# A change to a kernel

A Trainium2 kernel in raw Bass. Each change is traced through the code before it is run; then its result is given, and at the end why.

## The inputs

From the reference program:

~~~python
D_MODEL = 2048
BATCH = 1
SEQ = 256
DEPTH = 1
CHUNK = 64
Q_BLOCK = 128
HEAD_DIM = 128
N_HEADS = 4
BRANCH_W = N_HEADS * HEAD_DIM
N_BRANCH = 3
LEFT_CHUNKS = 8
BAND = (LEFT_CHUNKS + 1) * CHUNK
MAX_REL = 128
N_REL = 2 * MAX_REL + 1
QKVG_COLS = N_BRANCH * 4 * BRANCH_W
IN_COLS = QKVG_COLS + N_HEADS + N_BRANCH * D_MODEL
EPS = 1e-6
NEG = -1e30
CTX_LEN = 256
GRID_W = 64
N_DIR = 2
MIX_WIDTH = D_MODEL
GLA_HEADS = 4
GLA_WIDTH = MIX_WIDTH // 2
GLA_DV = GLA_WIDTH // GLA_HEADS
GLA_DK = GLA_DV // 2
GLA_LR = 16
GLA_NORMALIZER = 16.0
MLSTM_HEADS = 4
MLSTM_WIDTH = MIX_WIDTH - GLA_WIDTH
MLSTM_DV = MLSTM_WIDTH // MLSTM_HEADS
MLSTM_DK = MLSTM_DV // 2
D_FF = 128 * ((8 * D_MODEL // 3 + 127) // 128)
CONV_K = 3
PROJ_SIZES = (GLA_HEADS * GLA_DK, GLA_HEADS * GLA_DK, GLA_WIDTH, GLA_WIDTH, GLA_LR,
              MLSTM_HEADS * MLSTM_DK, MLSTM_HEADS * MLSTM_DK, MLSTM_WIDTH, MLSTM_WIDTH,
              N_DIR * 2 * MLSTM_HEADS)
PROJ_WIDTH = sum(PROJ_SIZES)
def setup_inputs(seed=0):
    out = dict(first_inputs(seed))
    for name, value in second_inputs(seed + 1).items():
        if name != "x":
            out[name + "_2"] = value
    return out
def setup_inputs(seed=0):
    import zlib
    import numpy as np
    out = dict(_drawn_inputs(seed))
    spreads = {}
    factors = {'norm_g': 5.242,
     'b_f': 51.096,
     'b_gate': 8.0,
     'qk_norm_g': 8.0,
     'b_mod_2': 18.256,
     'gla_g_norm_2': 26.152,
     'mlstm_g_norm_2': 200.0,
     'conv_b_2': 64.0,
     'ctx_2': 4.028,
     'c_ctx_2': 3.323,
     'g_norm1_2': 6.475,
     'g_norm2_2': 8.0,
     'gla_w_lr_2': 3.074,
     'gla_b_lr_2': 8.0}
    for name, (base, spread) in spreads.items():
        noise = np.random.default_rng([zlib.crc32(name.encode()), seed]).standard_normal(out[name].shape)
        drawn = base * np.exp(spread * noise) if base else spread * noise
        out[name] = __import__('jax').numpy.asarray(drawn.astype(out[name].dtype))
    for name, factor in factors.items():
        out[name] = (out[name] * factor).astype(out[name].dtype)
    return out
~~~

## The kernel

This version passes the check below. Parts that the changes do not touch are left out, as marked.

~~~python
import concourse.bass as bass
from concourse import mybir
import numpy as np
F32 = mybir.dt.float32
F32R = mybir.dt.float32r
I32 = mybir.dt.int32
ROOT_BITS = 0x5F3759DF
ALU = mybir.AluOpType
ACT = mybir.ActivationFunctionType
AX_X = mybir.AxisListType.X
P = 128
T = 256
RT = T // P
D = 2048
KC = D // P
NBLK = 512
UK = 2
SLOTS = 4
BU = KC // UK
HD = 128
HEADS = 4
BW = HEADS * HD
# ... lines 23 to 29 left out
FCH = FF // P
GDV = 256
NORMALIZER = 16.0
DC = D // NBLK
# ... lines 34 to 43 left out
U_FFN = U_OUT2 + DC * BU
FB = 22
U_DOWN = U_FFN + FB * BU
DU = (FCH + 1) // UK
# ... lines 48 to 110 left out
PE_MODS = 8
SUMS = 8
SUM_W = 2 * NBLK
PAIR_SUMS = (2, 3)
def mod_places():
    after, loads, copies = {}, {}, {}
# ... lines 117 to 154 left out
def build(nc, a):
# ... lines 156 to 164 left out
    cs = at("cs", [P, KC, 32], F32, 93.5)
    mrow = at("mrow", [P, NBLK], F32, 95.5)
    mraw = at("mraw", [P, SLOTS, UK, NBLK], F32, 97.5)
    x_sb = at("x_sb", [P, RT, D], F32, 113.5)
# ... lines 169 to 179 left out
    sg = at("sg", [P, RT, NBLK], F32, 193.5)
# ... lines 181 to 190 left out
    gbias = at("gbias", [P, 1], F32, 206.5)
    stat = at("stat", [P, 64], F32, 206.625)
# ... lines 193 to 202 left out
    xres = at("xres", [P, RT, D], F32, 161.5)
# ... lines 204 to 233 left out
    gtb = at("gtb", [P, D], F32, 129.5)
    gtr = at("gtr", [2, D], F32, 137.5)
    tmp_dn = at("tmp_dn", [P, RT, NBLK], F32, 191.5)
# ... lines 237 to 245 left out
    x2_sb = at("x2_sb", [P, RT, D], F32, 48)
    squares = at("squares", [P, RT, NBLK], F32, 195.5)
    gt2b = at("gt2b", [P, D], F32, 64)
    gfin = at("gfin", [P, D], F32, 72)
# ... lines 250 to 253 left out
    gemm_ps = nc.alloc_psum_tensor("gemm_ps", [P, 2, RT, NBLK], F32)
    ps = nc.alloc_psum_tensor("ps", [P, 4, NBLK], F32)
    pA, pB, pC, pD = (ps[:, i] for i in range(4))
# ... lines 257 to 263 left out
    def S(name):
        if name not in sems:
            sems[name] = nc.alloc_semaphore(name)
        return sems[name]
# ... lines 268 to 275 left out
    evac_act, evac_dve = S("evac_act"), S("evac_dve")
# ... lines 277 to 284 left out
    xv = a["x"].rearrange("o (r p) d -> p (o r) d", p=P)
    QKVG_COLS = NBR * 4 * BW
    GATE0 = QKVG_COLS + HEADS
    with nc.Block() as block:
        @block.sync
        def _(sp):
            def unit(q, slot, src):
                if not (isinstance(q, int) and q == 0):
                    sp.wait_ge(lo_done, 4 * q + slot + 1 - SLOTS)
                sp.dma_start(raw[:, slot, 0:src.shape[1], 0:src.shape[2]], src).then_inc(raw_in[slot], 16)
            def mod_unit(m, i):
                if not (isinstance(m, int) and 2 * m + i // SLOTS == 0):
                    sp.wait_ge(mod_used, BU * m + i + 1 - SLOTS)
                sp.dma_start(mraw[:, i % SLOTS], w_mod[:, UK * i:UK * i + UK, bass.ds(m * NBLK, NBLK)]).then_inc(mod_in[i % SLOTS], 16)
            def sum_unit(n, j):
                if isinstance(n, int) and 16 * n + j < SLOTS:
                    sp.wait_ge(mod_used, BU * (PE_MODS - 1) + 4 + j + 1)
                else:
                    sp.wait_ge(sum_used, 16 * n + j + 1 - SLOTS)
                src = w_mod[:, j, bass.ds(PE_MODS * NBLK + n * SUM_W, SUM_W)]
                sp.dma_start(mraw[:, j % SLOTS].rearrange("p k c -> p (k c)"), src).then_inc(mod_in[j % SLOTS], 16)
# ... lines 306 to 311 left out
            def fetches(block):
                def of(i):
                    for unit_of in MOD_LOADS.get((block, i), ()):
                        mod_unit(unit_of // BU, unit_of % BU)
# ... lines 316 to 321 stand in the diff
            sp.dma_start(vrows[48:52, :], a["qk_norm_g"].rearrange("o g p -> (o g) p")).then_inc(S("vec_in"), 16)
            sp.dma_start(vrows[52:54, :], a["gla_g_norm_2"].rearrange("o (j p) -> (o j) p", p=P)).then_inc(S("vec_in"), 16)
            sp.dma_start(vrows[54:56, :], a["mlstm_g_norm_2"].rearrange("o (j p) -> (o j) p", p=P)).then_inc(S("vec_in"), 16)
# ... lines 325 to 332 stand in the diff
                unit(i // SLOTS, i % SLOTS, w_in[:, UK * i:UK * i + UK, 0:NBLK])
            sp.dma_start(fl[:, 0, 0:HEADS], a["b_f"][0].partition_broadcast(P)).then_inc(S("wf_in"), 16)
            sp.wait_ge(S("wf_zero"), 1)
            sp.dma_start(wf[:, :, 0:HEADS], w_in[:, :, QKVG_COLS:GATE0]).then_inc(S("wf_in"), 16)
            sp.wait_ge(S("rel_ext"), 1)
            sp.dma_start(ext_d, rel_ext).then_inc(S("rel_out"), 16)
# ... lines 339 to 341 left out
            sp.wait_ge(S("rel_out"), 16)
            diagonals = bass.AP(tensor=ext_d.tensor, offset=1, ap=[[1, P], [384, HEADS], [1, T]])
            sp.dma_start(relb[:], diagonals).then_inc(S("rel_in"), 16)
# ... lines 345 to 347 left out
            for g in range(DC):
                if g:
                    sp.wait_ge(brow_set, g)
                sp.dma_start(bsrc[:, :], bg[0, g * NBLK:(g + 1) * NBLK].partition_broadcast(2)).then_inc(brow_in, 16)
# ... lines 352 to 356 left out
            with sp.Fori(0, DC // 2) as n:
                for c2 in range(2):
                    c = 2 * n + c2
                    for j in range(2):
                        sp.wait_ge(brow_set, DC + 2 * c + j)
                        sp.dma_start(bsrc[:, :], bg[0, bass.ds((j + 1) * D + c * NBLK, NBLK)].partition_broadcast(2)).then_inc(brow_in, 16)
# ... lines 363 to 381 left out
            def ffn_units(q, f, n):
                for i in range(BU):
                    slot = i % SLOTS
                    sp.wait_ge(lo_done, 4 * q + i + 1 - SLOTS)
                    dst = raw[:, slot, :, 0:2 * n].rearrange("p k (s c) -> p k s c", s=2)
                    for s in range(2):
                        sp.dma_start(dst[:, :, s], w_up2[:, UK * i:UK * i + UK, s, bass.ds(f, n)]).then_inc(raw_in[slot], 16)
            with sp.Fori(0, FB - 1) as i:
                ffn_units(U_FFN // SLOTS + 2 * i, T * i, T)
            ffn_units(U_FFN // SLOTS + 2 * (FB - 1), T * (FB - 1), P)
            with sp.Fori(0, DC // 2) as i:
                for k in range(2):
                    for u in range(DU):
                        s = DU * k + u
                        q = U_DOWN // SLOTS + 2 * DU // SLOTS * i + s // SLOTS
# ... lines 397 to 404 stand in the diff
        def _(pool):
            with pool.Fori(0, PE_MODS) as m:
                pool.wait_ge(mod_evac, m + 1)
                for g in range(4):
                    pool.dma_start(mod_d[g, :, bass.ds(m * NBLK, NBLK)], mrow[32 * g:32 * g + 2, :]).then_inc(mod_out, 16)
                pool.wait_ge(mod_out, 64 * (m + 1))
            def sum_store(lo, hi):
                for n in range(lo, hi):
                    pool.wait_ge(mod_evac, PE_MODS + n + 1)
                    for half in range(2):
                        col = PE_MODS * NBLK + n * SUM_W + half * NBLK
                        pool.dma_start(mod_d[0, 0:1, col:col + NBLK], mrow[32 * half:32 * half + 1, :]).then_inc(mod_out, 16)
                    pool.wait_ge(mod_out, 64 * PE_MODS + 32 * (n + 1))
            sum_store(0, 4)
            pool.wait_ge(evac_dve, 12)
            pool.dma_start(xres[:], xv).then_inc(S("xres_in"), 16)
            for r in range(2):
                for v in range(2):
                    for g in range(4):
                        at_row = 64 * v + 16 * g
                        pool.dma_start(mvr[at_row:at_row + 16, r], mod_d[g, r, v * D:(v + 1) * D].rearrange("(j p) -> j p", p=P)).then_inc(S("mvr_in"), 16)
            pool.dma_start(mvb[:, :], a["b_mod_2"][0, 0:2 * D].rearrange("(j p) -> j p", p=P)).then_inc(S("mvr_in"), 16)
# ... lines 427 to 434 left out
            pool.wait_ge(evac_dve, 16)
            pool.dma_start(x1_d, xres[:]).then_inc(S("x1_out"), 16)
# ... lines 437 to 442 left out
            pool.dma_start(gtr[0:1], mod_d[0, 0:1, 2 * D:3 * D]).then_inc(S("gtr_in"), 16)
            pool.dma_start(gtr[1:2], a["b_mod_2"][:, 2 * D:3 * D]).then_inc(S("gtr_in"), 16)
            pool.dma_start(xres[:], x1_d).then_inc(S("xres_in2"), 16)
            pool.dma_start(mvr[0:32, 0], mod_d[0, 0, 3 * D:5 * D].rearrange("(j p) -> j p", p=P)).then_inc(S("mvr_in2"), 16)
            pool.dma_start(mvb[:, :], a["b_mod_2"][0, 3 * D:5 * D].rearrange("(j p) -> j p", p=P)).then_inc(S("mvr_in2"), 16)
# ... lines 448 to 453 left out
            pool.wait_ge(evac_dve, 20)
            pool.dma_start(x2_d, xres[:]).then_inc(S("x2_out"), 16)
            pool.wait_ge(S("x2_out"), 16)
            pool.wait_ge(used, U_DOWN)
            pool.dma_start(x2_sb[:], x2_d).then_inc(S("x2_in"), 16)
            pool.dma_start(gfin[:], a["g_final_2"].partition_broadcast(P)).then_inc(S("x2_in"), 16)
            pool.wait_ge(S("f_fv"), FB)
            pool.dma_start(gtr2[0:1], mod_d[0, 0:1, 5 * D:6 * D]).then_inc(S("gtr2_in"), 16)
            pool.dma_start(gtr2[1:2], a["b_mod_2"][:, 5 * D:6 * D]).then_inc(S("gtr2_in"), 16)
        @block.scalar
        def _(act):
# ... lines 465 to 469 left out
            def split(q, slot, ffn=False):
# ... lines 471 to 473 left out
                act.activation(w_hi[:, slot], raw[:, slot], ACT.Copy).then_inc(hi_done, 1)
            def splits(q, lo, hi, ffn=False):
                for i in range(lo, hi):
                    split(q + i // SLOTS, i % SLOTS, ffn)
            def turned(use, g):
                G = BU * tr_use[use] + g
                act.wait_ge(S("tr_val"), G + 1)
                act.activation(a_hi[:, UK * g:UK * g + UK], tmpT[:, g % 2], ACT.Copy).then_inc(S("tr_hi"), 1)
            def head(r, h, i):
                hh = HEADS * r + h
                src = br[r % 2]
                if i == (5 if hh == 0 else 4):
# ... lines 486 to 489 left out
                    act.activation(qkgT[:, 1], pA[:, T:2 * T], ACT.Copy if r == 2 else ACT.Identity,
                                   scale=ks).then_inc(S("h_qkT"), 1)
                if i == (6 if r < 2 else 5):
                    if r < 2:
                        act.wait_ge(S("h_mx"), 4 * r + h + 1)
                        for rt in range(RT):
                            n = P * (rt + 1)
                            ins = act.activation(probs[:, rt, 0:n], pC[:, rt * T:rt * T + n], ACT.Exp,
                                                 bias=stat[:, 16 + rt:17 + rt], accum_out=stat[:, 20 + rt:21 + rt])
                        ins.then_inc(S("h_exp"), 1)
                    else:
                        act.wait_ge(S("h_L"), hh + 1)
                        me(act.activation(zwork[:, 0], pC[:, 0:3 * P], ACT.Abs))
                        me(act.activation(zwork[:, 0], zwork[:, 0], ACT.Exp, scale=-1.0))
                        act.activation(zwork[:, 0], zwork[:, 0], ACT.Ln, bias=1.0).then_inc(S("h_sp"), 1)
                if i == 8 and r == 2:
                    act.wait_ge(S("h_R"), h + 1)
                    act.activation(probsT[:, :], pC[:, 0:3 * P], ACT.Exp).then_inc(S("h_PTs"), 1)
                if i == 9:
# ... lines 509 to 523 stand in the diff
                    me(act.activation(fl[:, 3:5, 0:HEADS], fl[:, 1:3, 0:HEADS], ACT.Abs))
                    me(act.activation(fl[:, 3:5, 0:HEADS], fl[:, 3:5, 0:HEADS], ACT.Exp, scale=-1.0))
                    act.activation(fl[:, 3:5, 0:HEADS], fl[:, 3:5, 0:HEADS], ACT.Ln, bias=1.0).then_inc(S("f_sp"), 1)
            def bias_row(n, row_used):
# ... lines 528 to 530 left out
                act.activation(brow[0:2, :], bsrc[:, :], ACT.Identity, scale=stat[0:2, 46:47]).then_inc(brow_hi, 1)
            for seg in range(4):
                for b in range(4):
                    B = 4 * seg + b
                    if seg == 3:
                        bias_row(b, U_GATE0 + BU * (b - 1) + 6)
                    for i in range(2, 10):
# ... lines 538 to 543 stand in the diff
                            forget_gates(B, i)
                    act.wait_ge(used, BU * (B + 1))
                    if seg < 3:
                        act.activation(br[seg % 2][:, :, b * BW:(b + 1) * BW], gemm_ps[:, B % 2],
                                       ACT.Silu if b == 3 else ACT.Copy).then_inc(evac_act, 1)
                    else:
                        act.activation(xn[:, :, b * NBLK:(b + 1) * NBLK], gemm_ps[:, B % 2],
                                       ACT.Sigmoid).then_inc(evac_act, 1)
            splits(U_UP0 // SLOTS, 2, UPU * DC + 2)
            with act.Fori(0, DC) as c:
                q = U_PAIRS // SLOTS + 2 * PAIR // SLOTS * c
                for j in range(2):
                    bias_row(DC + 2 * c + j, U_PAIRS + 2 * PAIR * c + (6 if j else 6 - PAIR))
                    splits(q, PAIR * j + 2, PAIR * j + BU + 2)
                    act.wait_ge(used, U_PAIRS + 2 * PAIR * c + PAIR * j + BU)
                    act.wait_ge(evac_dve, DC + 2 * c + j)
                    act.activation(sg[:], gemm_ps[:, 0], ACT.Sigmoid).then_inc(evac_act, 1)
                    splits(q, PAIR * j + BU + 2, PAIR * j + PAIR + 2)
            def sums(src, rt):
# ... lines 563 to 578 stand in the diff
                return act.activation(out, out, ACT.Ln, bias=1.0)
            for c in range(DC):
                for i in range(2, 10):
                    if c == 0:
                        turned("merged", i - 2)
                    splits(U_OUT // SLOTS + 2 * c, i, i + 1)
                    if c == 1 and i in (4, 7):
                        if i == 4:
                            act.wait_ge(S("ctx_in"), 16)
                            act.wait_ge(evac_dve, 12)
# ... lines 589 to 591 left out
            for cb in range(6):
                for i in range(2, 10):
                    splits(U_CTX // SLOTS + 2 * cb, i, i + 1)
                    if cb == 5:
                        turned("x1", i - 2)
                    if cb == 1 and i in (3, 6):
                        act.wait_ge(evac_dve, 16)
                        sums(xres, (i - 3) // 3)
                act.wait_ge(used, U_CTX + BU * (cb + 1))
                dst = cm if cb < 3 else cg
                act.activation(dst[:, :, cb % 3 * NBLK:(cb % 3 + 1) * NBLK], gemm_ps[:, (B_CTX + cb) % 2], ACT.Copy).then_inc(evac_act, 1)
            pre = sx[:, 0:2].rearrange("p a b -> p (a b)").rearrange("p (t d g h) -> p t d g h", t=4, d=2, g=2)
            sp8 = sx[:, 2].rearrange("p (t d h) -> p t d h", t=4, d=2)
            def step(s):
# ... lines 606 to 612 left out
                if s == 20:
                    act.wait_ge(S("m_FM"), 1)
                    act.activation(sx[:, 6, 0:16], sx[:, 5, 0:16], ACT.Exp, scale=-1.0).then_inc(S("m_em"), 1)
# ... lines 616 to 627 left out
                if 34 <= s < 62:
                    h, i = (s - 34) // 7, (s - 34) % 7 + 2
                    if i == 2:
                        act.wait_ge(S("m_T"), h + 1)
                        act.activation(mkT[:, :], pA, ACT.Copy, scale=SCALE).then_inc(S("m_kT"), 1)
                    if i in (5, 7):
                        act.wait_ge(S("m_arg"), 2 * h + (i == 7) + 1)
                        act.activation(mpT[:, :], mpT[:, :], ACT.Exp, scale=-1.0).then_inc(S("m_exp"), 1)
# ... lines 636 to 638 left out
                if s == 62:
                    act.wait_ge(S("g_S"), 1)
                    act.activation(state[:, 0].rearrange("p h v -> p (h v)"), ps[:, 0:2].rearrange("p a b -> p (a b)"),
                                   ACT.Copy).then_inc(S("g_state"), 1)
# ... lines 643 to 651 left out
                if s in (73, 81, 89, 98):
                    h = (73, 81, 89, 98).index(s)
                    act.wait_ge(S("g_o"), 4 * h + 4)
                    act.activation(y[:, :, h * GDV:(h + 1) * GDV], pD.rearrange("p (r v) -> p r v", r=RT),
                                   ACT.Copy).then_inc(S("g_y"), 1)
            def head_squares(g, summed):
                for rt in range(RT):
                    me(act.activation(hsq[:, rt], y[:, rt, g * GDV:(g + 1) * GDV], ACT.Square,
                                      accum_out=sx[:, 8, 8 * rt + g:8 * rt + g + 1]))
                act.activation(stat[:, 40:41], gbias[:, 0:1], ACT.Copy).then_inc(summed, 1)
# ... lines 662 to 666 left out
            def gla_consume(k):
                gc, j = k // 2, k % 2
                h, c = gc // 4, gc % 4
                if j == 0 and gc and c % 2 == 0:
                    act.activation(sc[:, 2], take()[:, 0:P], ACT.Copy).then_inc(S("g_free"), 1)
                if k == 32:
                    return
                if j == 0 and c == 0:
                    bank = take()
# ... lines 676 to 678 left out
                    act.activation(gqT[:, 1], bank[:, T:2 * T], ACT.Copy).then_inc(S("g_free"), 1)
                if j == 0:
                    bank = take()
# ... lines 682 to 684 left out
                    act.activation(fq[:, gc % 2], bank[:, P:2 * P], ACT.Exp).then_inc(S("g_free"), 1)
                bank = take()
                if k >= 2:
                    act.wait_ge(S("g_sc"), k - 1)
                act.activation(ek[:, k % 2].rearrange("p l t -> p (l t)"), bank, ACT.Exp).then_inc(S("g_free"), 1)
            for xb in range(12):
# ... lines 691 to 694 left out
                at_col = ((xb + 2) % 4 if xb >= 8 else xb % 4) * NBLK
                dst = (xm, xg, gates)[xb // 4][:, :, at_col:at_col + NBLK]
                if xb == 0:
                    act.wait_ge(S("x1_out"), 16)
                act.activation(dst, gemm_ps[:, (B_X + xb) % 2],
                               ACT.Copy if xb < 8 else ACT.Sigmoid if xb < 10 else ACT.Silu).then_inc(evac_act, 1)
            for c in range(DC):
                for i in range(2, 10):
                    if c == 0:
                        turned("y", i - 2)
                    splits(U_OUT2 // SLOTS + 2 * c, i, i + 1)
                    if c == 0:
                        step(96 + i)
                    if c and i == 5:
                        act.wait_ge(evac_dve, 16 + c)
                        squares_of(c - 1, xres, lambda rt: y[:, rt, (c - 1) * NBLK:c * NBLK])
                    n = 8 * c + i - 8
# ... lines 712 to 720 stand in the diff
                    act.activation(sil[:, 0:finish], acc[:, 0:finish], ACT.Silu).then_inc(S("f_sil"), 1)
                if i == 5 and finish:
                    act.wait_ge(S("f_fv"), b - 1)
                    act.activation(ft_hi[:, bass.ds((b - 2) * 2, finish)], fv[:, 0:finish], ACT.Copy).then_inc(S("f_hi"), 1)
                if i == 6 and start:
                    act.wait_ge(S("f_T"), b)
                    src = pA[:, 0:start * T].rearrange("p (f y x) -> p f y x", f=start, y=4)
                    for f in range(start):
                        ins = act.activation(gp[:, f, 1:5, 1:65], src[:, f], ACT.Copy)
                    me(ins)
                    for f in range(start):
                        fc = (b - 1) * 2 + f
                        ins = act.activation(acc[:, f].rearrange("p (y x) -> p y x", y=4), gp[:, f, 0:4, 0:64], ACT.Identity,
                                             scale=cw[:, bass.ds(fc, 1)], bias=cw[:, bass.ds(9 * FCH + fc, 1)])
                    ins.then_inc(S("f_tap0"), 1)
            def ffn_block(b, par, start=2, finish=2):
# ... lines 737 to 744 left out
                act.activation(ub[:, par], gemm_ps[:, par], ACT.Copy).then_inc(evac_act, 1)
# ... lines 746 to 756 left out
            for i in range(2, 10):
                splits(U_DOWN // SLOTS, i, i + 1)
                ffn_hook(22, i, 0, 1, 2)
            for i in range(2, 10):
                splits(U_DOWN // SLOTS + 2, i, i + 1)
                ffn_hook(23, i, 1, 0, 1)
            splits(U_DOWN // SLOTS, 18, DU + 2)
            act.wait_ge(S("gt_ps"), DC + 1)
            act.activation(gt2b[:, :], ps[:].rearrange("p a b -> p (a b)"), ACT.Copy, scale=-1.0).then_inc(S("gt_in"), 1)
            splits(U_DOWN // SLOTS, DU + 2, DU + 4)
# ... lines 767 to 777 stand in the diff
            def split(q, slot):
                dve.wait_ge(hi_done, 4 * q + slot + 1)
                dve.tensor_tensor(w_lo[:, slot], raw[:, slot], w_hi[:, slot].bitcast(F32), ALU.subtract).then_inc(lo_done, 1)
            def splits(q, lo, hi):
                for i in range(lo, hi):
                    split(q + i // SLOTS, i % SLOTS)
            def inverse_root(ss, r, mean_of, t, u):
                me(dve.tensor_scalar(t, ss, 1.0 / mean_of, EPS, ALU.mult, ALU.add))
                me(dve.tensor_scalar(r.bitcast(I32), t.bitcast(I32), 1, None, ALU.logical_shift_right))
                me(dve.tensor_scalar(r.bitcast(I32), r.bitcast(I32), -1.0, float(ROOT_BITS), ALU.mult, ALU.add))
                me(dve.tensor_scalar(t, t, -0.5, None, ALU.mult))
                for _ in range(3):
                    me(dve.tensor_tensor(u, r, r, ALU.mult))
                    me(dve.tensor_tensor(u, u, t, ALU.mult))
                    me(dve.scalar_tensor_tensor(out=r, in0=u, scalar=1.5, in1=r, op0=ALU.add, op1=ALU.mult))
            def turned(use, g, scale=None, bias=None):
# ... lines 794 to 797 left out
                bank = ps[:, g % 2]
                if scale is None:
                    dve.tensor_copy(tmpT[:, g % 2].rearrange("p a b -> p (a b)"), bank).then_inc(S("tr_val"), 1)
                else:
                    for k in range(UK):
                        kc = UK * g + k
                        b = bias[:, kc:kc + 1] if bias is not None else None
                        ins = dve.tensor_scalar(tmpT[:, g % 2, k], bank[:, k * T:(k + 1) * T], scale[:, kc:kc + 1], b,
                                                ALU.mult, ALU.add if bias is not None else ALU.bypass)
                    ins.then_inc(S("tr_val"), 1)
            def turned_rest(use, g):
# ... lines 809 to 814 stand in the diff
                    ins = dve.tensor_scalar(diag[:, rt], ident, stat[:, 34 + rt:35 + rt], None, ALU.mult)
                ins.then_inc(S("diag_set"), 1)
            def q_and_k(hh):
                h = hh % HEADS
                return br[hh // HEADS % 2][:, :, 0:2 * BW].rearrange("p r (t c) -> p r t c", t=2)[:, :, :, h * HD:(h + 1) * HD]
            def normed(n):
                inverse_root(stat[:, 0:4], stat[:, 4:8], HD, stat[:, 8:12], stat[:, 12:16])
                for rt in range(RT):
                    for t in range(2):
                        c = 2 * rt + t
                        ins = dve.tensor_scalar(qkn[:, rt, t], q_and_k(n)[:, rt, t], stat[:, 4 + c:5 + c], None, ALU.mult)
                ins.then_inc(S("h_pre"), 1)
            def head(r, h, i):
# ... lines 828 to 844 left out
                if i == 6 and r < 2:
                    dve.wait_ge(S("h_L"), hh + 1)
                    if r < 2:
# ... lines 848 to 850 left out
                        dve.tensor_scalar(stat[:, 16:18], stat[:, 18:20], -1.0, None, ALU.mult).then_inc(S("h_mx"), 1)
                if i == (7 if r < 2 else 6):
# ... lines 853 to 859 left out
                    else:
# ... lines 861 to 863 left out
                        dve.tensor_tensor(zwork[:, 1], zwork[:, 1], C("strict"), ALU.mult).then_inc(S("h_p"), 1)
# ... lines 865 to 867 left out
                if i == 9:
# ... lines 869 to 871 left out
                    dve.tensor_tensor(yT[:, :], pB[:, 0:T], qkgT[:, 2], ALU.mult).then_inc(S("h_y"), 1)
# ... lines 873 to 945 left out
            for seg in range(4):
                for b in range(4):
                    B = 4 * seg + b
# ... lines 949 to 960 left out
            for c in range(DC):
                splits(U_UP0 // SLOTS, UPU * c + 2, UPU * c + 4)
                dve.wait_ge(used, U_UP0 + UPU * (c + 1))
                cols = slice(c * NBLK, (c + 1) * NBLK)
# ... lines 965 to 997 left out
            def modulation_vectors():
# ... lines 999 to 1001 left out
                for j in range(2):
                    for kc in range(4):
                        at_col = 8 * (1 - j) + 2 * kc
# ... lines 1005 to 1053 left out
            def step(s):
# ... lines 1055 to 1094 left out
                if 23 <= s < 31:
# ... lines 1096 to 1098 left out
                    dst = y[:, t, 2 * BW + d * BW:2 * BW + (d + 1) * BW] if t < 2 else la[:, t - 2, d]
# ... lines 1100 to 1106 left out
                if 34 <= s < 62:
# ... lines 1108 to 1122 left out
                    if i in (5, 7):
# ... lines 1124 to 1126 left out
                        for n, (t, lo, hi) in enumerate(tiles[d]):
                            at0 = 2 * P * n
                            dst = mpT[:, at0:at0 + hi - lo]
# ... lines 1130 to 1132 left out
                        for q in (a0, a1):
                            dst = mpT[:, q * P:(q + 1) * P]
                            ins = dve.tensor_tensor(dst, dst, C("le" if d else "ge"), ALU.mult)
                        ins.then_inc(S("m_s"), 1)
                    if i == 8:
# ... lines 1138 to 1144 left out
                        for d in range(2):
                            for rt in range(RT):
                                dst = y[:, rt, D // 2 + h * GDV:D // 2 + (h + 1) * GDV]
                                src = (pD, pA)[d][:, rt * GDV:(rt + 1) * GDV]
# ... lines 1149 to 1179 left out
            def gated(g):
                cols = slice(g * GDV, (g + 1) * GDV)
# ... lines 1182 to 1186 left out
            def gla_mult(k):
# ... lines 1188 to 1192 left out
                if j == 0:
                    dve.wait_ge(S("g_free"), base_turn + 1)
                    dve.tensor_tensor(cr[:, rt], cr[:, rt], q if d != rt else kk, ALU.mult)
                    dve.tensor_tensor(fq[:, gc % 2], fq[:, gc % 2], q, ALU.mult).then_inc(S("g_f"), 1)
# ... lines 1197 to 1200 left out
                dve.tensor_tensor(ek[:, k % 2], ek[:, k % 2], bc(q, 4), ALU.mult).then_inc(S("g_mult"), 1)
            def gla_mask(k):
# ... lines 1203 to 1209 left out
                dve.tensor_tensor(masked[:], pC.rearrange("p (l t) -> p l t", l=4), lpair[:, d, 4 * j:4 * j + 4],
                                  ALU.mult).then_inc(S("g_masked"), 1)
# ... lines 1212 to 1219 left out
            for xb in range(12):
                for i in range(2, 10):
                    splits(U_X // SLOTS + 2 * xb, i, i + 1)
                    modulation(B_X + xb, i)
                    step(8 * xb + i)
            for c in range(DC):
                for i in range(2, 10):
# ... lines 1227 to 1229 left out
                    splits(U_OUT2 // SLOTS + 2 * c, i, i + 1)
                    if c == 0:
                        step(96 + i)
                    if c == 1 and i == 7:
                        dve.wait_ge(S("mv_ps"), 2)
                        mod_vectors(pC[:, 0:32], 124, vec[:, 32:48], pC[:, P:P + 32], parts=1)
                        dve.engine_nop().then_inc(S("mv_done"), 1)
                dve.wait_ge(S("gt_in"), c + 1)
# ... lines 1238 to 1243 stand in the diff
                me(ins)
# ... lines 1245 to 1251 stand in the diff
                    dve.wait_ge(S("f_sil"), b - 1)
                    dve.tensor_tensor(fv[:, 0:finish], sil[:, 0:finish], pB[:, 0:finish * T].rearrange("p (f t) -> p f t", f=finish),
                                      ALU.mult).then_inc(S("f_fv"), 1)
                if i == 6 and finish:
# ... lines 1256 to 1292 left out
            for i in range(2, 10):
                splits(U_DOWN // SLOTS, i, i + 1)
                ffn_hook(22, i, 0, 1, 2)
            for i in range(2, 10):
# ... lines 1297 to 1319 stand in the diff
                        halfway=None, turning=None, turned=None,
                        turning_next=None):
                if turning:
                    turned = turning[0]
# ... lines 1324 to 1354 left out
            def mod_group(m, half):
                if half == 0 and not (isinstance(m, int) and m == 0):
                    pe.wait_ge(mod_evac, m)
                for slot in range(SLOTS):
                    pe.wait_ge(mod_in[slot], 16 * (2 * m + half + 1))
# ... lines 1360 to 1410 left out
            def head(r, h, u):
                hh = HEADS * r + h
                src = br[r % 2]
# ... lines 1414 to 1469 left out
                if u == 6:
                    pe.wait_ge(S("h_PTs"), hh + 1)
                    pe.wait_ge(S("h_gT"), hh + 1)
                    v = src[:, :, 2 * BW + h * HD:2 * BW + (h + 1) * HD]
                    pe.matmul(pB[:, 0:T], v[:, 0], probsT[:, 0:T], start=True, stop=False)
                    pe.matmul(pB[:, P:T], v[:, 1], probsT[:, T:3 * P], start=False, stop=True).then_inc(S("h_O"), 1)
# ... lines 1476 to 1481 stand in the diff
                if (B, u) == (2, 1):
                    pe.wait_ge(S("f_copied"), 1)
                    stacked(fparts).then_inc(S("f_ps"), 1)
                if (B, u) == (3, 1):
                    pe.wait_ge(S("f_log"), 1)
                    lf = [fl[:, 5 + rt, 0:HEADS] for rt in range(RT)]
                    crow = pC[0:HEADS, 0:T]
                    pe.matmul(crow[:, 0:P], lf[0], C("neg_pre_in"), start=True, stop=True)
                    pe.matmul(crow[:, P:T], lf[0], C("neg_all"), start=True, stop=False)
                    pe.matmul(crow[:, P:T], lf[1], C("neg_pre_in"), start=False, stop=True).then_inc(S("f_c"), 1)
# ... lines 1492 to 1498 stand in the diff
                    B = 4 * seg + b
                    if B >= 2:
                        pe.wait_ge(evac_act, B - 1)
                    def after(u):
                        if seg:
                            head(seg - 1, b, u)
                        else:
                            forget_gates(B, u)
                        if seg == 3 and u == 4:
                            add_row(b, B % 2)
                        modulation(B, u)
                    product(BU * B, 0, B % 2, a_hi, a_lo, BU, after=after,
                            turning=("x", x_sb, True, 0) if B == 0 else None)
            pe.wait_ge(S("h_ylo"), NBR * HEADS)
            for c in range(DC):
                B = B_UP0 + c
                if c < 2:
                    pe.wait_ge(evac_act, B - 1)
                else:
                    pe.wait_ge(evac_dve, c - 1)
                product(U_UP0 + UPU * c, UPU * c, B % 2, ys_hi, ys_lo, UPU)
            pe.wait_ge(evac_dve, DC)
            with pe.Fori(0, DC // 2) as n:
                for c2 in range(2):
                    c = 2 * n + c2
                    for j in range(2):
# ... lines 1525 to 1532 left out
                        pe.wait_ge(evac_dve, DC + 2 * c + j)
                        product(u0 + BU, PAIR * j + BU, 1, ys_hi, ys_lo, UPU, chunk0=4 * (j + 1))
            pe.wait_ge(evac_dve, 12)
            for c in range(DC):
                pe.wait_ge(evac_dve, 12 + c - 1 if c else 12)
# ... lines 1538 to 1557 left out
            for cb in range(6):
                if cb < 2:
                    pe.wait_ge(evac_dve, 15 + cb)
# ... lines 1561 to 1574 left out
            def step(s):
# ... lines 1576 to 1614 left out
                if 28 <= s < 32:
# ... lines 1616 to 1620 left out
                    bank = (pC, pA)[m % 2]
# ... lines 1622 to 1691 left out
            def gla_fill(k):
# ... lines 1693 to 1701 left out
                if j == 0 and c == 0:
# ... lines 1703 to 1705 left out
                    bank = give()
# ... lines 1707 to 1711 left out
                if j == 0:
                    bank = give()
# ... lines 1714 to 1721 left out
                bank = give()
# ... lines 1723 to 1856 left out
~~~

## The check

Each version is built for the chip and then run in the instruction-level simulator with its race detector on. The run must end, and the outputs must be finite and agree with the reference within bounds. A version can fail by a data race, a semaphore race, a deadlock, NaN or inf, wrong values, a read of memory that it has not written, or a refusal by the build. The simulator fills memory that was never written with NaN and refuses most reads of bytes that still belong to an earlier tile.

## Change 1, to the kernel above

~~~diff
--- before.py
+++ after.py
@@ -316,6 +316,8 @@
                     for row in SUM_LOADS.get((block, i), ()):
                         sum_unit(row // 16, row % 16)
                 return of
+            for rt in range(RT):
+                sp.dma_start(x_sb[:, rt], xv[:, rt]).then_inc(S(f"x_in{rt}"), 16)
             sp.dma_start(cst[:, 0:P], a["const"][:, 0:P]).then_inc(S("ident_in"), 16)
             for i, name in enumerate(("norm_g", "g_norm1_2", "g_norm2_2")):
                 sp.dma_start(vrows[16 * i:16 * i + 16, :], a[name].rearrange("o (j p) -> (o j) p", p=P)).then_inc(S("vec_in"), 16)
@@ -325,8 +327,6 @@
             sp.dma_start(vrows[56:72, :], a["c_2"].rearrange("o (j p) -> (o j) p", p=P)).then_inc(S("vec_in"), 16)
             sp.dma_start(vrows[72:88, :], a["c_ctx_2"].rearrange("(j p) -> j p", p=P)).then_inc(S("vec_in"), 16)
             sp.dma_start(rrows[0:HEADS, 0:2 * MAX_REL + 1], a["rel_bias"].rearrange("o h m -> (o h) m")).then_inc(S("vec_in"), 16)
-            for rt in range(RT):
-                sp.dma_start(x_sb[:, rt], xv[:, rt]).then_inc(S(f"x_in{rt}"), 16)
             units(w_in, 0, 0, count=SLOTS)
             sp.dma_start(cst[:, P:], a["const"][:, P:]).then_inc(S("const_in"), 16)
             for i in range(SLOTS, BU):
@@ -397,8 +397,11 @@
                         rows = w_dn[:, UK * u:min(UK * u + UK, FCH), bass.ds((2 * i + k) * NBLK, NBLK)]
                         unit(q, s % SLOTS, rows)
             for n in range(4):
-                sp.wait_ge(S("out_done"), n + 1)
                 rt, cols = n // 2, slice(n % 2 * D // 2, (n % 2 + 1) * D // 2)
+                if n % 2 == 0:
+                    sp.wait_ge(S("out_left"), rt + 1)
+                else:
+                    sp.wait_ge(S("out_right"), 2 * (rt + 1))
                 sp.dma_start(out_v[:, rt, cols], x2_sb[:, rt, cols]).then_inc(S("out_in"), 16)
             sp.wait_ge(S("out_in"), 64)
         @block.gpsimd
@@ -509,15 +512,17 @@
                     act.wait_ge(S("h_y"), hh + 1)
                     act.activation(ys_hi[:, hh], yT[:, :], ACT.Copy).then_inc(S("h_yhi"), 1)
             act.wait_ge(S("eps_set"), 1)
+            me(act.activation(stat[:, 41:42], gbias[:, 0:1], ACT.Square))
             for rt in range(RT):
                 act.wait_ge(S(f"x_in{rt}"), 16)
                 act.activation(br[0][:, rt], x_sb[:, rt], ACT.Square, accum_out=stat[:, 32 + rt:33 + rt])
             act.activation(stat[:, 40:41], gbias[:, 0:1], ACT.Copy).then_inc(S("n_ss"), 1)
-            act.wait_ge(S("cs_zero"), 1)
-            for r in range(2):
-                ins = act.activation(cs[:, :, r], pC[:, 56 + 16 * r:72 + 16 * r], ACT.Silu)
-            ins.then_inc(S("cs_set"), 1)
             splits(0, 0, 2)
+            def condition():
+                act.wait_ge(S("cs_zero"), 1)
+                for r in range(2):
+                    ins = act.activation(cs[:, :, r], pC[:, 56 + 16 * r:72 + 16 * r], ACT.Silu)
+                ins.then_inc(S("cs_set"), 1)
             def forget_gates(B, i):
                 if (B, i) == (2, 6):
                     act.wait_ge(S("f_val"), 1)
@@ -538,6 +543,8 @@
                         if B == 0:
                             turned("x", i - 2)
                         splits(2 * B, i, i + 1)
+                        if (B, i) == (0, 6):
+                            condition()
                         if seg:
                             head(seg - 1, b, i)
                         else:
@@ -563,16 +570,21 @@
                 act.activation(xn[:, rt], src[:, rt], ACT.Square, accum_out=stat[:, 32 + rt:33 + rt])
                 if rt == RT - 1:
                     act.activation(stat[:, 40:41], gbias[:, 0:1], ACT.Copy).then_inc(S("n_ss"), 1)
+            sq_done = [0]
+            def square_of(c, rt, src, junk):
+                at_col = 48 + DC * rt + c
+                sq_done[0] += 1
+                act.activation(junk(rt), src[:, rt, c * NBLK:(c + 1) * NBLK], ACT.Square,
+                               accum_out=stat[:, at_col:at_col + 1]).then_inc(S("sq_done"), 1)
+                act.wait_ge(S("sq_done"), sq_done[0])
             def squares_of(c, src, junk):
                 for rt in range(RT):
-                    at_col = 48 + DC * rt + c
-                    ins = act.activation(junk(rt), src[:, rt, c * NBLK:(c + 1) * NBLK], ACT.Square, accum_out=stat[:, at_col:at_col + 1])
-                me(ins)
-            def sum_of_parts():
-                for rt in range(RT):
-                    ins = act.activation(stat[:, 56 + DC * rt:56 + DC * (rt + 1)], stat[:, 48 + DC * rt:48 + DC * (rt + 1)], ACT.Copy,
-                                         accum_out=stat[:, 32 + rt:33 + rt])
-                ins.then_inc(S("n_ss"), 1)
+                    square_of(c, rt, src, junk)
+            def last_squares(src, junk, nth):
+                act.wait_ge(S("tile_in"), nth)
+                square_of(DC - 1, 0, src, junk)
+                act.wait_ge(evac_dve, 20 if nth == 1 else 20 + DC)
+                square_of(DC - 1, 1, src, junk)
             def log_sigmoid_part(out, src):
                 me(act.activation(out, src, ACT.Abs))
                 me(act.activation(out, out, ACT.Exp, scale=-1.0))
@@ -712,9 +724,7 @@
                     if 0 <= n < DC:
                         act.wait_ge(S("gt_ps"), n + 1)
                         act.activation(gtb[:, n * NBLK:(n + 1) * NBLK], pC, ACT.Copy, scale=-1.0).then_inc(S("gt_in"), 1)
-            act.wait_ge(evac_dve, 20)
-            squares_of(DC - 1, xres, lambda rt: y[:, rt, (DC - 1) * NBLK:DC * NBLK])
-            sum_of_parts()
+            last_squares(xres, lambda rt: y[:, rt, (DC - 1) * NBLK:DC * NBLK], 1)
             def ffn_hook(b, i, par, start, finish):
                 if i == 3 and finish:
                     act.wait_ge(S("f_acc"), b - 1)
@@ -767,11 +777,16 @@
             for c in range(DC):
                 if 0 < c < DC - 1:
                     splits(U_DOWN // SLOTS, DU * c + 4, DU * (c + 1) + 4)
+                if c < DC - 1:
+                    act.wait_ge(evac_dve, 21 + c)
+                    squares_of(c, x2_sb, lambda rt: squares[:, rt])
                 if c == DC - 2:
                     splits(U_DOWN // SLOTS, DU * (c + 1) + 4, DC * DU)
-                act.wait_ge(evac_dve, 21 + c)
-                squares_of(c, x2_sb, lambda rt: squares[:, rt])
-            sum_of_parts()
+            last_squares(x2_sb, lambda rt: squares[:, rt], 2)
+            act.wait_ge(S("root_out"), 1)
+            for rt in range(RT):
+                act.activation(x2_sb[:, rt, 0:D // 2], x2_sb[:, rt, 0:D // 2], ACT.Identity,
+                               scale=stat[:, 34 + rt:35 + rt]).then_inc(S("out_left"), 1)
         @block.vector
         def _(dve):
             me = Count(dve, S("dve_own"))
@@ -809,6 +824,15 @@
                 dve.wait_ge(S("tr_hi"), BU * tr_use[use] + g + 1)
                 dve.tensor_tensor(a_lo[:, UK * g:UK * g + UK], tmpT[:, g % 2],
                                   a_hi[:, UK * g:UK * g + UK].bitcast(F32), ALU.subtract).then_inc(S("tr_lo"), 1)
+            def sum_of_parts(nth):
+                dve.wait_ge(S("sq_done"), 2 * DC * nth)
+                me(dve.tensor_reduce(stat[:, 32:34], stat[:, 48:56].rearrange("p (r c) -> p r c", r=RT), AX_X, ALU.add))
+            def last_block(dst, bank, gate, tmp):
+                cols = slice((DC - 1) * NBLK, D)
+                for rt in range(RT):
+                    me(dve.tensor_tensor(tmp[:, rt], gemm_ps[:, bank, rt], gate[:, cols], ALU.mult))
+                    ins = dve.tensor_tensor(dst[:, rt, cols], dst[:, rt, cols], tmp[:, rt], ALU.add)
+                    ins.then_inc(evac_dve if rt else S("tile_in"), 1)
             def diagonals():
                 inverse_root(stat[:, 32:34], stat[:, 34:36], D, stat[:, 36:38], stat[:, 38:40])
                 for rt in range(RT):
@@ -1238,6 +1262,9 @@
                 if c == 0:
                     dve.wait_ge(S("xres_in2"), 16)
                 dve.wait_ge(used, U_OUT2 + BU * (c + 1))
+                if c == DC - 1:
+                    last_block(xres, c % 2, gtb, sg)
+                    continue
                 cols = slice(c * NBLK, (c + 1) * NBLK)
                 for rt in range(RT):
                     ins = dve.tensor_tensor(sg[:, rt], gemm_ps[:, c % 2, rt], gtb[:, cols], ALU.mult)
@@ -1245,7 +1272,7 @@
                 dve.tensor_tensor(xres[:, :, cols], xres[:, :, cols], sg[:], ALU.add).then_inc(evac_dve, 1)
             dve.wait_ge(S("cw_ps"), 1)
             dve.tensor_copy(cw[:, :], pC[:, 0:10 * FCH]).then_inc(S("gp_zero"), 1)
-            dve.wait_ge(S("n_ss"), 4)
+            sum_of_parts(1)
             diagonals()
             def ffn_hook(b, i, par, start, finish):
                 if i == 4 and finish:
@@ -1297,23 +1324,35 @@
                 splits(U_DOWN // SLOTS + 2, i, i + 1)
                 ffn_hook(23, i, 1, 0, 1)
             for c in range(DC):
-                splits(U_DOWN // SLOTS, 18 if c == 0 else DU * c + 2, min(DU * (c + 1) + 2, DC * DU))
+                if c:
+                    splits(U_DOWN // SLOTS, DU * c + 2, DU * c + 10)
+                    done = slice((c - 1) * NBLK, c * NBLK)
+                    dve.wait_ge(S("sq_done"), 2 * DC + 2 * c)
+                    for rt in range(RT):
+                        dve.tensor_tensor(x2_sb[:, rt, done], x2_sb[:, rt, done], gfin[:, done], ALU.mult).then_inc(S("g_done"), 1)
+                splits(U_DOWN // SLOTS, 18 if c == 0 else DU * c + 10, min(DU * (c + 1) + 2, DC * DU))
                 if c == 0:
                     dve.wait_ge(S("gt_in"), DC + 1)
                     dve.wait_ge(S("x2_in"), 32)
                 dve.wait_ge(used, U_DOWN + DU * (c + 1))
+                if c == DC - 1:
+                    last_block(x2_sb, c % 2, gt2b, tmp_dn)
+                    continue
                 cols = slice(c * NBLK, (c + 1) * NBLK)
                 for rt in range(RT):
                     ins = dve.tensor_tensor(tmp_dn[:, rt], gemm_ps[:, c % 2, rt], gt2b[:, cols], ALU.mult)
                 me(ins)
                 dve.tensor_tensor(x2_sb[:, :, cols], x2_sb[:, :, cols], tmp_dn[:], ALU.add).then_inc(evac_dve, 1)
-            dve.wait_ge(S("n_ss"), 5)
+            sum_of_parts(2)
+            dve.wait_ge(S("g_done"), 2 * (DC - 1))
             inverse_root(stat[:, 32:34], stat[:, 34:36], D, stat[:, 36:38], stat[:, 38:40])
+            dve.engine_nop().then_inc(S("root_out"), 1)
             for rt in range(RT):
-                for half in range(2):
-                    cols = slice(half * D // 2, (half + 1) * D // 2)
-                    dve.scalar_tensor_tensor(out=x2_sb[:, rt, cols], in0=x2_sb[:, rt, cols], scalar=stat[:, 34 + rt:35 + rt],
-                                             in1=gfin[:, cols], op0=ALU.mult, op1=ALU.mult).then_inc(S("out_done"), 1)
+                third, last = slice(2 * NBLK, 3 * NBLK), slice(3 * NBLK, D)
+                root = stat[:, 34 + rt:35 + rt]
+                dve.tensor_scalar(x2_sb[:, rt, third], x2_sb[:, rt, third], root, None, ALU.mult).then_inc(S("out_right"), 1)
+                dve.scalar_tensor_tensor(out=x2_sb[:, rt, last], in0=x2_sb[:, rt, last], scalar=root,
+                                         in1=gfin[:, last], op0=ALU.mult, op1=ALU.mult).then_inc(S("out_right"), 1)
         @block.tensor
         def _(pe):
             def product(u0, slot0, bank, hi, lo, units, chunk0=0, after=None, chunks=None, n=NBLK,
@@ -1476,6 +1515,7 @@
             def forget_gates(B, u):
                 if (B, u) == (0, 7):
                     pe.wait_ge(S("const_in"), 16)
+                    pe.wait_ge(S("cs_set"), 1)
                 if (B, u) == (1, 7):
                     pe.wait_ge(S("wf_in"), 32)
                     narrow_product(wf).then_inc(S("f_parts"), 1)
@@ -1492,7 +1532,6 @@
             pe.wait_ge(S("ident_in"), 16)
             pe.wait_ge(S("vec_in"), 144)
             pe.transpose(pC[:, 0:88], vrows[0:88, :], ident[0:88, 0:88]).then_inc(S("n_vecT"), 1)
-            pe.wait_ge(S("cs_set"), 1)
             pe.wait_ge(S("diag_set"), 1)
             for seg in range(4):
                 for b in range(4):
~~~

### Trace

1. The hunks in order:
   - SP: the two `x_sb` loads move to the front (`x_in0`, `x_in1`).
   - SP: the final stores wait on `out_left`/`out_right`, not `out_done`.
   - ACT prologue: an extra `Square` writes `stat[:, 41:42]`. The `cs` Silu becomes `condition()`, called at block 0, i=6.
   - ACT: `square_of` increments and waits on `sq_done`. `last_squares` uses `tile_in` and `evac_dve`. ACT's `sum_of_parts` goes.
   - ACT: the order in the down loop changes, and a final `Identity` scales the left half of `x2_sb`.
   - DVE: `sum_of_parts`, `last_block`, the `gfin` multiplies (`g_done`), `root_out`, and a right half scaled in two pieces.
   - PE: the `cs_set` wait moves from the start into `forget_gates(0, 7)`.

2. Moved `x_sb` loads. They carry no wait before or after the move, and keep one semaphore per half. `x_sb` starts at 113.5, where `mraw` (97.5 + 16 KiB) ends. The consumer is still `act.wait_ge(S(f"x_in{rt}"), 16)`, so the new queue position affects timing only.

3. Warm-up `Square`. It reads `gbias[:, 0:1]` after `eps_set`, the same bytes the `Copy` to `stat[:, 40:41]` reads later. It is wrapped in `me`, so ACT's own count stays in step. Column 41 lies outside every printed use. Uses in the omitted lines cannot be checked, though this write comes very early.

4. `condition()`. Could PE overwrite pC[:, 56:88] before ACT reads it? PE no longer waits for `cs_set` before block 0. During block 0 the turning goes through `ps[:, g % 2]`, that is pA and pB, and the product writes `gemm_ps`. The first pC writers after the vector transpose come later: `narrow_product(wf)` in block 1, `stacked`/`crow` in blocks 2 and 3, heads from segment 1. `pe.wait_ge(S("cs_set"), 1)` at (0, 7) precedes all of them. `modulation(B, u)` follows `forget_gates(B, u)` in `after`, so the u=7 modulation is covered. Any at (0, u<7) depends on `mod_places`, which is left out.

5. Deadlock around `cs_set`. ACT reaches `condition()` after `turned("x", 4)` and the split of unit 6. It needs `cs_zero` from DVE, which was formerly needed before block 0. PE at after(7) waits for ACT at i=6. ACT before that needs turns 0..4, which PE issues no later than its unit work up to about 4 or 5, and unit data from SP. Slot reuse for unit 6 needs unit 2 used, which is before after(7). No cycle appears. An unseen DVE wait on `cs_set` cannot be excluded, but no printed line has one.

6. `n_ss`. ACT now posts 1 for x and one for each of the two `sums` passes. The two DVE waits for 4 and 5 are removed with the two increments, so no orphan wait remains in the printed code.

7. `sq_done` counts. First pass: c=0,1,2 give 6, `last_squares` gives 8. DVE waits 2*4*1 = 8. Second pass ends at 16, and DVE waits 16. Each increment is followed by an ACT wait for that exact value, so no wait can be met by a different increment. Column 48+4*rt+c gives 48..51 and 52..55. The reduce views `stat[:, 48:56]` as [P,2,4] and yields [P,2] into 32:34, fp32 in SBUF, legal on DVE. Does the second pass overwrite columns still being reduced? Its first square waits for `evac_dve` 21, issued after the first reduce, whose `me` completed.

8. `last_block`, first use, c=3, bank 1. For rt=0 the product into `sg[:, 0]` is waited by `me`, then the add increments `tile_in` to 1. For rt=1 the add raises `evac_dve` to 20. The total remains one increment per block, matching the pool's `wait_ge(evac_dve, 20)`. The pool stores both halves though only rt=1's add carries that increment. The VectorE queue is strict FIFO as the Trainium skill's PSUM page says, so the increment on rt=1's add also covers rt=0's add. ACT's rt=0 square proves nothing to the pool. A second tie is `me` on rt=1's product, issued after rt=0's add: the own-count wait covers that product, a later DVE instruction than the add. The Vector page says a held next op does not start until the pipe empties, and that this is no data-visibility fence; the stale reads it measured were immediately following reads. Here two further DVE instructions intervene, and that page says one intervening op removes the stale read. This closes it.

9. ACT reading `xres[:, 0]` while DVE writes `xres[:, 1]` touches disjoint bytes. The junk, y columns 1536:2048, was last read by the c=0 turns; the rt=0 square comes after unit `U_OUT2 + 32` is used.

10. Second use, down projection. FCH=43, DU=22. Before the loop ACT has split to unit 26. DVE c=0 splits 18..24, adds, raises 21. ACT squares c=0 (`sq_done` 10), then splits 26..48. DVE c=1 splits 24..32, waits 2*4+2 = 10, multiplies columns 0:512 by `gfin`, then splits 32..46 and raises 22. ACT squares c=1 (12), splits 48..70, waits 23. DVE c=2 needs only units below 68, already covered, so the moved wait before the last splits cannot stall. ACT squares c=2 (14), splits 70..88. DVE c=3 splits 68..76, waits 14, then splits 76..88. ACT waits `tile_in` 2 only after that. No cycle.

11. Does the `gfin` multiply run before the square reads the block? The wait 8+2c covers both rt squares of c-1. DVE's own add to that block reaches it through `evac_dve`, then ACT, then `sq_done`, so the read after write is ordered. `gfin` itself is waited by `x2_in` 32 at c=0.

12. Buffers. `tmp_dn` 191.5..195.5 and `squares` 195.5..199.5 abut without overlap, so ACT junk and DVE temporaries do not meet. ACT's rt=1 square waits `evac_dve` 24 = 20+DC, the last block's increment.

13. Tail. `g_done` reaches 3*2 = 6 and is waited. `inverse_root` ends in `me`, so `engine_nop` posts `root_out` after the root landed. ACT scales 0:1024, already times `gfin`. DVE scales 1024:1536 (also times `gfin`) and applies root and `gfin` to 1536:2048. Each column gets each factor exactly once. ACT and DVE regions are disjoint, and stores come last.

14. Stores: n=0 waits left 1, n=1 right 2, n=2 left 2, n=3 right 4. Each rt raises left once and right twice, each semaphore from one engine. `out_in` ends at 64.

15. The counts and formulas all close. The riskiest change is the later `cs_set`, closed for printed uses by the PE wait at (0, 7), with early modulation matmuls or an early pC writer as the residue. Forecast: the version passes.

Verdict before the run: it passes the check (chance of passing: 82 in 100).

### Result

The version passed the check. It also gave the right result on a Trainium2 chip.

## Why change 1 passed

A near version deadlocked:

~~~text
DeadlockException: Deadlock detected!
simulate(): machine quiescent with 52 timeline(s) still parked — deadlock:
  core 0 I-17505: parked on SemWait { wait: SyncWait { sync_type: semaphore, id: 117, ant_name: Some("lo_done"), wait_mode: sem_ge_imm, wait_value: Some(677), wait_reg: None }, receive_overhead_ns: 29 }
  core 0 I-1752
~~~

From that version to this one:

~~~diff
--- before.py
+++ after.py
@@ -778,9 +778,9 @@
                 if 0 < c < DC - 1:
                     splits(U_DOWN // SLOTS, DU * c + 4, DU * (c + 1) + 4)
-                if c == DC - 2:
-                    splits(U_DOWN // SLOTS, DU * (c + 1) + 4, DC * DU)
                 if c < DC - 1:
                     act.wait_ge(evac_dve, 21 + c)
                     squares_of(c, x2_sb, lambda rt: squares[:, rt])
+                if c == DC - 2:
+                    splits(U_DOWN // SLOTS, DU * (c + 1) + 4, DC * DU)
             last_squares(x2_sb, lambda rt: squares[:, rt], 2)
             act.wait_ge(S("root_out"), 1)
~~~

The easiest place to break is the down projection's tail. DVE at c=3 runs `splits(U_DOWN // SLOTS, DU * c + 2, DU * c + 10)`, offsets 68 to 75, then waits `sq_done` for 2*4 + 2*3 = 14 before splitting 76 to 87. That value comes from ACT's `squares_of(2, ...)`.

This version lets ACT wait `evac_dve` 23 and square block 2 before its last `splits`, offsets 70 to 87. DVE reaches 23 with units below 68, which ACT has already split, so neither side waits on the other.

The near version put those last splits first. Offset 80 reuses the raw slot of offset 76, and SP's `unit` waits `lo_done` to cover 76. DVE raises that only after `sq_done` 14, which ACT reaches only after splitting through 87. ACT, SP and DVE close a cycle.

The message shows a wait for `lo_done` 677. That is likely PE's wait for offset 76, U_DOWN + 77, if U_DOWN is 600; its value is not printed, and the message does not name the engine. The two versions differ only in this order. The deciding rule comes from the code: with `SLOTS = 4`, ACT cannot finish splits whose slots DVE frees only after ACT's own later signal.

The trace in hindsight. The forecast was right. Step 10 decided it: it placed ACT's squares of c=2 (14) before `splits 70..88`, and DVE's wait for 14 between 68..76 and 76..88. It tested only whether the earlier wait could stall, not what the opposite order would do, and step 15 named `cs_set` as the riskiest change instead.

Steps 4 and 5 rested on left-out lines (`mod_places`, the bank of `stacked`) and an estimate, "about 4 or 5"; step 3 also could not see every use of column 41. Step 8 stretched a same-engine remark of the Trainium skill's Vector page to a pool DMA. The pass settles these doubts for the simulator, and the chip run gave the right result.

To carry over. When a wait is moved across a batch of slot-limited splits on one engine, find the last unit whose slot the other engine frees before its own wait, and check that the signal it awaits is issued before the batch goes more than SLOTS units beyond that.
